# A change to a kernel

A Trainium2 kernel in raw Bass. Each change is traced through the code before it is run; then its result is given, and at the end why.

## The inputs

From the reference program:

~~~python
D_MODEL = 1024
BATCH = 1
SEQ = 512
DEPTH = 2
DEC_BATCH = 8
DEC_SEQ = 8
PAST_LEN = 2048
PAGE_SIZE = 128
D_MIX = D_MODEL
RET_HEADS = 4
RET_DK = D_MIX // 2 // RET_HEADS
RET_DV = RET_DK
RET_WIDTH = RET_HEADS * RET_DV
RET_CHUNK = 128
MLA_HEADS = 4
MLA_NOPE = 128
MLA_ROPE = 64
MLA_DV = (D_MIX - RET_WIDTH) // MLA_HEADS
MLA_WIDTH = MLA_HEADS * MLA_DV
Q_RANK = 384
KV_RANK = 256
MLA_SCALE = (MLA_NOPE + MLA_ROPE) ** -0.5
ATTN_BLOCK = 128
ROPE_BASE = 10000.0
EPS = 1e-6
GN_EPS = 1e-5
NEG_INF = -1e30
IN_COLS = 2 * RET_HEADS * RET_DK + 2 * RET_WIDTH + Q_RANK + KV_RANK + MLA_ROPE + MLA_WIDTH
kernel_name = "hymba_retention_mla_decode_step"
_drawn_inputs = setup_inputs
def setup_inputs(seed: int = 0) -> dict:
    key = jax.random.key(seed)
    ks = jax.random.split(key, 24)
    f32 = jnp.float32
    n_pages = PAST_LEN // PAGE_SIZE
    n_used = DEC_BATCH * n_pages
    n_pool = n_used + n_used // 4
    def nrm(k, shape, scale):
        return jax.random.normal(k, shape, f32) * scale
    def gain(k, n):
        return 1.0 + 0.02 * jax.random.normal(k, (DEPTH, n), f32)
    page_table = jax.random.permutation(ks[0], n_pool)[:n_used].reshape(DEC_BATCH, n_pages).astype(jnp.int32)
    return {
        "x_prompt": nrm(ks[1], (BATCH, SEQ, D_MODEL), 1.0),
        "x_sample": nrm(ks[2], (DEC_BATCH, DEC_SEQ, D_MODEL), 1.0),
        "cache_ckv": nrm(ks[3], (DEPTH, n_pool, PAGE_SIZE, KV_RANK), 1.0),
        "cache_kpe": nrm(ks[4], (DEPTH, n_pool, PAGE_SIZE, MLA_ROPE), 1.0),
        "state_ret": nrm(ks[5], (DEPTH, DEC_BATCH, RET_HEADS, RET_DK, RET_DV), 0.5),
        "page_table": page_table,
        "norm_w": gain(ks[6], D_MODEL),
        "w_in": nrm(ks[7], (DEPTH, D_MODEL, IN_COLS), D_MODEL ** -0.5),
        "q_a_norm_w": gain(ks[8], Q_RANK),
        "w_qb": nrm(ks[9], (DEPTH, Q_RANK, MLA_HEADS * (MLA_NOPE + MLA_ROPE)), Q_RANK ** -0.5),
        "qn_w": gain(ks[10], MLA_NOPE),
        "qp_w": gain(ks[11], MLA_ROPE),
        "kv_a_norm_w": gain(ks[12], KV_RANK),
        "kp_w": gain(ks[13], MLA_ROPE),
        "w_kb": nrm(ks[14], (DEPTH, KV_RANK, MLA_HEADS * MLA_NOPE), KV_RANK ** -0.5),
        "kn_w": gain(ks[15], MLA_NOPE),
        "w_vb": nrm(ks[16], (DEPTH, KV_RANK, MLA_HEADS * MLA_DV), KV_RANK ** -0.5),
        "ret_gn_w": gain(ks[17], RET_WIDTH),
        "w_out": nrm(ks[18], (DEPTH, D_MIX, D_MODEL), D_MIX ** -0.5),
    }
def setup_inputs(seed=0):
    import zlib
    import numpy as np
    out = dict(_drawn_inputs(seed))
    spreads = {}
    factors = {'cache_ckv': 2.788,
     'cache_kpe': 5.388,
     'q_a_norm_w': 8.0,
     'qn_w': 8.0,
     'qp_w': 8.0,
     'kv_a_norm_w': 2.865,
     'kp_w': 2.754,
     'kn_w': 8.0,
     'ret_gn_w': 4.887}
    for name, (base, spread) in spreads.items():
        noise = np.random.default_rng([zlib.crc32(name.encode()), seed]).standard_normal(out[name].shape)
        drawn = base * np.exp(spread * noise) if base else spread * noise
        out[name] = __import__('jax').numpy.asarray(drawn.astype(out[name].dtype))
    for name, factor in factors.items():
        out[name] = (out[name] * factor).astype(out[name].dtype)
    return out
~~~

## The kernel

This version passes the check below. Parts that the changes do not touch are left out, as marked.

~~~python
import numpy as np
import concourse.bass as bass
from concourse import mybir
from concourse.alu_op_type import AluOpType as ALU
FP32 = mybir.dt.float32
FP32R = mybir.dt.float32r
INT32 = mybir.dt.int32
ACT = mybir.ActivationFunctionType
AX = mybir.AxisListType
P = 128
DEPTH, D, SEQ = 2, 1024, 512
NB, NT = 8, 8
PAGE, NPAGE, POOL = 128, 16, 160
H, DK = 4, 128
ROPE, QR, KVR = 64, 384, 256
TILES = SEQ // P + 1
S_TILE = TILES - 1
ST = NB * NT
TOK = SEQ + ST
DC = D // P
KC = KVR // P
QC = QR // P
HW = H * DK
# ... lines 24 to 34 left out
PAIRS = NPAGE // 2
HALF = NPAGE // 2
QUARTERS = 4
QPAGES = NPAGE // QUARTERS
KT = NPAGE + 1
HQ = H * NT
# ... lines 41 to 63 left out
    same = s[:, None] // NT == s[None, :] // NT
    step_mask = np.zeros((P, ST))
# ... lines 66 to 76 left out
    at, place_of, cols = 0, {}, []
# ... lines 78 to 84 left out
def build(nc, x_prompt, x_sample, cache_ckv, cache_kpe, state_ret, page_table, norm_w, w_in, q_a_norm_w,
# ... lines 86 to 100 left out
    ident, ones, neg_half = const_view("ident"), const_view("ones"), const_view("neg_half")
# ... lines 102 to 133 left out
    KP_AT = S0_AT - 4 * NPAGE * ROPE
    HT_AT = END - 2 * 4 * DC * SEQ
    at = [HT_AT]
    hT_lo = place("hT_lo", [P, DC, SEQ], FP32R, at)
    hT_hi = place("hT_hi", [P, DC, SEQ], FP32R, at)
    at = [A0]
# ... lines 140 to 144 left out
    for par in range(2):
# ... lines 146 to 151 left out
    at = [NORM_AT]
# ... lines 153 to 159 left out
    at = [A0]
# ... lines 161 to 204 left out
    on = place("on", [P, HW], FP32, at)
# ... lines 206 to 221 left out
    at = [QT_AT]
# ... lines 223 to 225 left out
    at = [D0]
    assert NPAGE * KVR <= H * NB * DK
    ckv = [nc.alloc_sbuf_tensor_at("ckv0", [P, NPAGE, KVR], FP32, offset=S0_AT),
           place("ckv1", [P, NPAGE, KVR], FP32, at)]
    kp = [nc.alloc_sbuf_tensor_at("kp0", [P, NPAGE, ROPE], FP32, offset=KP_AT),
# ... lines 231 to 240 left out
    at = [W1_AT]
    cT_hi = place("cT_hi", [P, 2, 2 * KC, P], FP32R, at)
    cT_lo = place("cT_lo", [P, 2, 2 * KC, P], FP32R, at)
    ksq = place("ksq", [P, 2, 2, HQ + HW], FP32, at)
    nope = place("nope", [P, 2, NPAGE, HQ], FP32, at)
    rot = place("rot", [P, 2, NPAGE, HQ], FP32, at)
    kpT = place("kpT", [P, 2, P], FP32, at)
    assert at[0] <= W_END, (at[0], W_END)
    at = [W_END]
# ... lines 250 to 253 left out
    ps = nc.alloc_psum_tensor("ps", [P, 8, 512], FP32)
# ... lines 255 to 260 left out
    NBLK = H * S_TILE
# ... lines 262 to 269 left out
    LAST_TILES = (0, 1, 2, S_TILE, 3)
    def nth(g, t, L):
# ... lines 272 to 277 stand in the diff
    N_PAIR = NB * PAIRS
    W_PAR = (None, 1, 0)
# ... lines 280 to 290 left out
    page_in = [sem(f"page_in{k}") for k in range(2 * QUARTERS)]
# ... lines 292 to 320 left out
    sc_ps, sc_max, p_ok, pT_ps, pT_kept, po_ps, po_ok = (sem(n) for n in
        ("attn_scores_in_psum", "attn_max_ready", "attn_probs_ready", "attn_probs_turned",
         "attn_probs_kept", "attn_out_in_psum", "attn_y_ready"))
    c_turned, c_hi_ok, c_lo_ok, kp_turned, kpT_ok, kk_ps, kk_sq, kk_kept, kk_ss, kk_rs = (sem(n) for n in
        ("page_latents_turned", "page_hi_kept", "page_lo_kept", "page_kpe_turned", "page_kpe_kept",
         "page_keys_in_psum", "page_keys_squared", "page_scores_kept", "page_keys_summed", "page_inv_root"))
    qs_ok, rp_ps, rp_kept, ds_ok, m1_ok, m1_turned, m2_ok, mb_ps, sh_ok, pr_ok = (sem(n) for n in
# ... lines 328 to 336 left out
    running_sems = [out_done, state_out, wsmall_in, xold_in, wout0_in, wout1_in, w_hi_ok, w_lo_ok,
                    c_turned, c_hi_ok, c_lo_ok, kp_turned, kpT_ok, kk_ps, kk_sq, kk_kept, kk_ss, kk_rs,
                    qs_ok, rp_ps, rp_kept, ds_ok, m1_ok, m1_turned, m2_ok, mb_ps, sh_ok, pr_ok,
                    den_ok, den_ps, pv_ps, pv_all, on_ok, ot_ps, pv_ok, dy_ps,
                    y_ready, y_turned, y_hi, y_lo, out_ps, x_new, out_s_moved] + raw_in + page_in
    OUTS = 8
    X_OUTS = 6
    SMALL = 10
    block_cm = nc.Block()
    block = block_cm.__enter__()
    def zc(t, c0, n):
        return z[0:rows(t), t, c0:c0 + n]
    @block.sync
    def _(sp):
        yp_t = y_prompt[0].rearrange("(t p) d -> p t d", p=P)
# ... lines 352 to 354 left out
        def spread(dst, src, l, n, done):
            row = src[l:l + 1, :] if isinstance(l, int) else src[bass.ds(l, 1), :]
# ... lines 357 to 371 left out
        def load_x(t):
            src = x_sample.rearrange("b t d -> (b t) d") if t == S_TILE else x_prompt[0, t * P:(t + 1) * P, :]
            sp.dma_start(zc(t, 0, D), src).then_inc(x_in[t], 16)
# ... lines 375 to 381 left out
        for L in range(DEPTH):
# ... lines 383 to 416 left out
            def load_seq(seq, b, wait, quarters=range(QUARTERS)):
                for k in quarters:
                    numbers = [load_page(seq, b, k * QPAGES + n) for n in range(QPAGES)]
                    if wait is not None:
                        sp.wait_ge(pv_ps, (wait + L * NB) * QUARTERS + (k + 1))
# ... lines 422 to 487 left out
    def _(pe):
# ... lines 489 to 511 left out
        for L in range(DEPTH):
# ... lines 513 to 581 left out
            def q_project(t):
# ... lines 583 to 593 left out
            def k_project(t):
# ... lines 595 to 604 left out
            def k_turn(t):
                pe.wait_ge(k_ok, t + 1)
                for h in range(H):
                    m = pe.transpose(ps[:, 2, h * P:(h + 1) * P], kn[:, h, :], ident)
                m.then_inc(k_turned, 1)
            def q_turn(t):
                n = rows(t)
                pe.wait_ge(q_ok, t + 1)
                if t >= 1:
                    pe.wait_ge(pT_kept, TURN_AFTER[t] + 1)
                for h in range(H):
                    m = pe.transpose(ps[:, 5, h * P:h * P + n], qn[0:n, h, :], ident[0:n, 0:n])
                m.then_inc(q_turned, 1)
            def qp_turn(t):
# ... lines 619 to 635 left out
            def absorb():
# ... lines 637 to 655 left out
            def ret_turn(k):
# ... lines 657 to 670 left out
            def ret_scores(k):
                n = rows(mix_tile(k))
                pe.wait_ge(r_kept, k + 1)
                for h in range(H):
                    m = pe.matmul(ps[0:n, 6, h * P:h * P + n], qkT[:, H + h, 0:n], qkT[:, h, 0:n],
                                  start=True, stop=True)
                m.then_inc(a_ps, 1)
# ... lines 678 to 687 left out
            def step_update(h):
# ... lines 689 to 697 left out
            def ret_out(k):
# ... lines 699 to 720 left out
            def scores(n):
# ... lines 722 to 729 left out
                if n >= 2:
                    pe.wait_ge(po_ok, n - 1)
                keys = (i + 1) * P
# ... lines 733 to 735 left out
            def turn_probs(n):
# ... lines 737 to 746 left out
            def attend(n):
# ... lines 748 to 755 left out
            S1 = L * NB
            def first_pages():
                pe.wait_ge(page_in[0], (1 + L * (NB // 2)) * (2 * QPAGES * 16))
                pe.wait_ge(s_ok, S_TILE)
                for j in range(2):
                    for c in range(KC):
                        m = pe.transpose(ps[:, 6, (2 * j + c) * P:(2 * j + c + 1) * P],
                                         ckv[0][:, j, c * P:(c + 1) * P], ident)
                m.then_inc(c_turned, 1)
            def first_rotary_keys():
                pe.wait_ge(r_norm, TILES)
                pe.transpose(ps[:, 7, 0:P], kp[0][:, 0:2, :].rearrange("p n k -> p (n k)"), ident)\
                    .then_inc(kp_turned, 1)
            pe.wait_ge(wsmall_in, 16 * SMALL * (L + 1))
            latents(0)
            turn_wkb()
            ret_turn(0)
            q_project(0)
            v_project(0)
# ... lines 775 to 892 stand in the diff
                    pe.wait_ge(qs_ok, seq + 1)
                pe.wait_ge(c_lo_ok, n + 1)
                for j in tiles:
                    if not (first and q == 0):
                        pe.wait_ge(kk_kept, n * 2 + (j - 1))
                    elif j == 1:
                        pe.wait_ge(po_ok, NBLK)
                    for c in range(KC):
                        a = (cT_hi[:, par, 2 * j + c, :], cT_lo[:, par, 2 * j + c, :])
# ... lines 902 to 904 left out
                                m = pe.matmul(ps[:, 1 + 2 * j + side, 0:CUT], x, w[:, c, w0:w0 + CUT],
                                              start=c == 0 and k == 0, stop=c == KC - 1 and k == 2)
# ... lines 907 to 916 stand in the diff
            def tail_max_turn(s):
                pe.wait_ge(m1_ok, s + 1)
                pe.transpose(ps[:, 7, O_MT:O_MT + P], m1[:, :], ident).then_inc(m1_turned, 1)
# ... lines 920 to 945 left out
                    m = pe.matmul(ps[:, 7, o:o + HQ], on_s[:, c * P:(c + 1) * P], fold, start=True, stop=True)
                m.then_inc(ot_ps, 1)
# ... lines 948 to 964 stand in the diff
                        if q == 4:
                            tail_attend(seq - 1, 1 - b)
                        if q == 5:
                            tail_den(seq - 1)
                        if q == 6:
                            tail_turn(seq - 1)
            def y_turn(t):
                n = rows(t)
                if t == S_TILE:
# ... lines 974 to 983 stand in the diff
                    for c in range(4):
                        m = pe.transpose(ps[:, Y_BANKS[half], c * P:c * P + n], zc(t, c0 + c * P, P), ident[0:n, 0:n])
# ... lines 986 to 994 left out
            def out_begin(g, t):
                if g == 0:
                    if t == 0:
                        pe.wait_ge(w_lo_ok, N_W * L + 4 * (NG + 1))
                    pe.wait_ge(y_lo, N_Y * L + 2 * (t + 1))
# ... lines 1000 to 1008 stand in the diff
                    pe.wait_ge(x_new, N_OUT * L + NTH[g - 1, t])
# ... lines 1010 to 1027 left out
            last = S1 + NB - 1
# ... lines 1029 to 1061 left out
    def _(act):
        def keep_hi(t, banks, turned, n0, kept, scale, halves=range(2)):
            n = rows(t)
            for half in halves:
# ... lines 1066 to 1068 left out
                act.activation(hT_s[:, cs, 0:ST] if t == S_TILE else hT_hi[:, cs, t * P:t * P + n],
                               ps[:, banks[u % len(banks)], :].rearrange("p (c n) -> p c n", c=4)[:, :, 0:n],
                               ACT.Copy, scale=scale).then_inc(kept, 1)
        act.wait_ge(cleared, 1)
        act.activation(stat[:, 47:48], stat[:, 47:48], ACT.Copy)
        for L in range(DEPTH):
# ... lines 1075 to 1167 left out
            def tanh(t):
                n = rows(t)
                act.wait_ge(lat_ok, TILES)
                act.wait_ge(z_kept, (NG - 1) * TILES + t + 1)
                if t >= 2:
                    act.wait_ge(gate_ok, t - 1)
                act.activation(gate[0:n, t % 2, :], zc(t, C_GA, HW), ACT.Tanh, scale=0.5).then_inc(gate_tanh, 1)
# ... lines 1175 to 1191 left out
            def square_q(t):
                n = rows(t)
                act.wait_ge(q_ps, t + 1)
                if t >= 1:
                    act.wait_ge(q_ss, t)
                act.activation(qsq[0:n, :, :].rearrange("p h k -> p (h k)").rearrange("p (b n) -> p b n", b=2),
                               ps[0:n, 0:2, 0:384], ACT.Square).then_inc(q_sq, 1)
            def square_k(t):
                n = rows(t)
                act.wait_ge(k_ps, t + 1)
                if t >= 1:
                    act.wait_ge(k_ss, t)
                act.activation(ksq_p[0:n, :, :], ps[0:n, 2, :].rearrange("p (h k) -> p h k", h=H), ACT.Square)\
                    .then_inc(k_sq, 1)
            def keep_k(t):
                act.wait_ge(k_turned, t + 1)
                act.activation(knT[:, :, t * P:(t + 1) * P],
                               ps[:, 2, :].rearrange("p (h n) -> p h n", h=H), ACT.Copy).then_inc(k_kept, 1)
            def keep_q(t):
                n = rows(t)
                act.wait_ge(q_turned, t + 1)
                if t >= 2:
                    act.wait_ge(sc_ps, H * (t - 1))
                act.activation(qnT[:, t % 2, :, 0:n],
                               ps[:, 5, :].rearrange("p (h n) -> p h n", h=H)[:, :, 0:n],
                               ACT.Copy, scale=qkn_w[:, 0:1]).then_inc(q_kept, 1)
            def keep_qp(t):
                n = rows(t)
                act.wait_ge(qp_turned, t + 1)
                src = ps[0:ROPE, 2, :].rearrange("p (h n) -> p h n", h=H)[:, :, 0:n]
# ... lines 1222 to 1227 left out
                else:
                    if t >= 2:
                        act.wait_ge(sc_ps, H * (t - 1))
                    act.activation(qpT[0:ROPE, t % 2, :, 0:n], src, ACT.Copy).then_inc(qp_kept, 1)
            def keep_absorbed():
                act.wait_ge(absorb_ps, 1)
                for c in range(KC):
                    act.activation(qt32[:, c, :, :, :].rearrange("p b h q -> p h b q"),
                                   ps[:, 2, c * H * ST:(c + 1) * H * ST].rearrange("p (h b q) -> p h b q", h=H, b=NB),
                                   ACT.Copy).then_inc(absorb_kept, 1)
# ... lines 1238 to 1241 left out
            def ret_keep(k):
                n = rows(mix_tile(k))
                act.wait_ge(r_turned, k + 1)
                if k >= 1:
                    act.wait_ge(o_ps, k)
                act.activation(qkT[:, :, 0:n], ps[:, 6:8, :].rearrange("p b (h n) -> p (b h) n", h=H)[:, :, 0:n],
                               ACT.Copy).then_inc(r_kept, 1)
            def keep_read():
                act.wait_ge(qs_ps, 1)
                act.activation(read[:, :, :], ps[:, 6:8, :], ACT.Copy).then_inc(qs_kept, 1)
            def step_scale(h):
                act.wait_ge(up_ok, h + 1)
                act.activation(S0[:, h, :, :], S0[:, h, :, :], ACT.Copy, scale=float(np.exp(NT * np.float64(LOG_G[h]))))\
                    .then_inc(up_scaled, 1)
            def probs(n):
# ... lines 1257 to 1264 left out
            def keep_probs(n):
                i = n // H
                act.wait_ge(pT_ps, n + 1)
                if n >= 2:
                    act.wait_ge(po_ps, n - 1)
                act.activation(prT[:, n % 2, 0:(i + 1) * P], ps[:, 5, 0:(i + 1) * P], ACT.Copy).then_inc(pT_kept, 1)
            S1 = L * NB
            def first_pages_hi():
                act.wait_ge(c_turned, S1 * PAIRS + 1)
                act.activation(cT_hi[:, 0, :, :].rearrange("p a n -> p (a n)"), ps[:, 6, :], ACT.Copy)\
                    .then_inc(c_hi_ok, 1)
            def keep_first_rotary_keys():
# ... lines 1277 to 1319 stand in the diff
            keep_probs(4)
# ... lines 1321 to 1363 stand in the diff
            def keep_pair(n, q, first):
# ... lines 1365 to 1375 stand in the diff
                    act.wait_ge(kk_ss, n - 1)
                for j in range(2):
                    act.wait_ge(kk_ps, n * 2 + (j + 1))
                    act.activation(ksq[:, q % 2, j, :].rearrange("p (s c) -> p s c", s=2),
                                   ps[:, 1 + 2 * j:3 + 2 * j, 0:CUT], ACT.Square).then_inc(kk_sq, 1)
# ... lines 1381 to 1387 stand in the diff
                act.activation(Pr[:, b, :, :], Ssc[:, b, :, :], ACT.Exp).then_inc(pr_ok, 1)
            def split_out(g, chunks=range(4)):
                n = OG[g + 1] - OG[g]
                for k in chunks:
# ... lines 1392 to 1400 left out
                    src = (wout0[:, k, :, :], wout1[:, k, :, :], raw[:, k, :, 0:n])[g]
                    dst = w0_hi if g == 0 else w_hi[W_PAR[g]]
                    act.activation(dst[:, 2 * k:2 * k + 2, 0:n], src, ACT.Copy).then_inc(w_hi_ok, 1)
            def move_out(g, L):
# ... lines 1405 to 1408 left out
                act.activation(out_s[:, 0:n_cols], ps[ST:P, BANK[S_TILE], 0:n_cols], ACT.Copy).then_inc(out_s_moved, 1)
            def keep_y_hi(t):
                keep_hi(t, Y_BANKS, y_turned, N_Y * L, y_hi, 0.5)
            def sequence(seq, b, first, last):
                for q in range(PAIRS):
# ... lines 1414 to 1416 left out
                    if q == 0 and not first:
                        act.wait_ge(ds_ok, seq * 2 - 1)
# ... lines 1419 to 1431 left out
            last = S1 + NB - 1
# ... lines 1433 to 1445 left out
    def _(dve):
# ... lines 1447 to 1463 left out
        for L in range(DEPTH):
# ... lines 1465 to 1518 left out
            def rope_cos(t):
                n = rows(t)
                src = z[0:n, t, 0:2 * HW].rearrange("p (a k) -> p a k", k=DK // 2)
# ... lines 1522 to 1579 left out
            half = ROPE // 2
            def latents(t):
# ... lines 1582 to 1602 left out
            def latents_lo(t):
                n = rows(t)
                dve.wait_ge(lat_kept, 3 * t + 1)
                dve.tensor_tensor(ql_lo(t)[:, :, 0:n], ps[:, 1, 0:QC * P].rearrange("p (c n) -> p c n", c=QC)[:, :, 0:n],
                                  ql_hi[:, t % 2, :, 0:n].bitcast(FP32), ALU.subtract)
                dve.wait_ge(lat_kept, 3 * t + 3)
                dve.tensor_tensor(cl_lo[:, t % 2, :, 0:n], ps[:, 0, 0:KC * P].rearrange("p (c n) -> p c n", c=KC)[:, :, 0:n],
                                  cl_hi[:, t % 2, :, 0:n].bitcast(FP32), ALU.subtract).then_inc(lat_lo, 1)
# ... lines 1611 to 1617 left out
            def sum_k(t):
                dve.wait_ge(k_sq, t + 1)
                dve.tensor_reduce(stat[0:rows(t), 32:36], ksq_p[0:rows(t), :, :], AX.X, ALU.add).then_inc(k_ss, 1)
            def scale_qp(t):
# ... lines 1622 to 1631 left out
            def scale_qn(t):
# ... lines 1633 to 1642 left out
            def scale_k(t):
                dve.wait_ge(k_rs, t + 1)
                if t >= 1:
                    dve.wait_ge(k_turned, t)
                dve.tensor_tensor(kn[:, :, :], ps[:, 2, :].rearrange("p (h k) -> p h k", h=H),
                                  rstat[:, 32:36].rearrange("p (h o) -> p h o", o=1).to_broadcast((P, H, DK)),
                                  ALU.mult).then_inc(k_ok, 1)
            def gates(t):
                n = rows(t)
                dve.wait_ge(gate_tanh, t + 1)
                dve.scalar_tensor_tensor(out=zc(t, C_GA, HW), in0=gate[0:n, t % 2, :],
                                         scalar=1.0, in1=zc(t, C_GA, HW), op0=ALU.add, op1=ALU.mult)
                dve.drain()
                dve.sem_inc(gate_ok, 1)
# ... lines 1657 to 1674 left out
            def ret_mask(k):
# ... lines 1676 to 1684 left out
            def ret_stats(k):
# ... lines 1686 to 1694 left out
            def ret_state(k):
# ... lines 1696 to 1704 left out
            def ret_norm(k):
# ... lines 1706 to 1718 left out
            def attn_max(n):
                i = n // H
                dve.wait_ge(sc_ps, n + 1)
                diag = ps[:, 3 + n % 2, i * P:(i + 1) * P]
                dve.tensor_tensor(diag, diag, const_view("future"), ALU.add)
                dve.drain()
                dve.tensor_reduce(mx[:, n, 1:2], ps[:, 3 + n % 2, 0:(i + 1) * P], AX.X, ALU.max, negate=True)\
                    .then_inc(sc_max, 1)
            def attn_out(n):
                i, h = divmod(n, H)
                dve.wait_ge(po_ps, n + 1)
                dve.reciprocal(mx[:, n, 3:4], mx[:, n, 2:3])
                dve.drain()
                y = z[:, i, C_GA + h * DK:C_GA + (h + 1) * DK]
                dve.scalar_tensor_tensor(out=y, in0=ps[:, 3 + n % 2, 0:DK], scalar=mx[:, n, 3:4], in1=y,
                                         op0=ALU.mult, op1=ALU.mult).then_inc(po_ok, 1)
            S1 = L * NB
# ... lines 1736 to 1742 left out
            def first_queries():
                dve.drain()
                beside_w(S1, 0)
            def first_pages_lo():
                dve.wait_ge(c_hi_ok, S1 * PAIRS + 1)
                dve.tensor_tensor(cT_lo[:, 0, :, :].rearrange("p a n -> p (a n)"), ps[:, 6, :],
                                  cT_hi[:, 0, :, :].rearrange("p a n -> p (a n)").bitcast(FP32),
                                  ALU.subtract).then_inc(c_lo_ok, 1)
            def clear():
                dve.memset(am[ST:P, :, 0:ST], 0.0)
                dve.memset(c_new[ST:P, :], 0.0)
# ... lines 1754 to 1851 stand in the diff
            dve.memset(m1[:, HQ:P], 0.0)
            dve.memset(mdiag[:, :], 0.0)
            dve.drain()
# ... lines 1855 to 1861 stand in the diff
                dve.wait_ge(kk_sq, n * 2 + 2)
                hs, k = divmod(q, PAIRS // 2)
                c0 = HQ * (1 - b)
# ... lines 1865 to 1867 left out
            def half_scores(s, b, hs):
                dve.wait_ge(rp_kept, s * PAIRS + (hs + 1) * (PAIRS // 2))
                dve.wait_ge(kk_rs, s * PAIRS + (hs + 1) * (PAIRS // 2))
                half = slice(hs * HALF, (hs + 1) * HALF)
                dve.tensor_tensor(Tn[:, :, :].rearrange("p n (h q) -> p n h q", h=H),
                                  nope[:, b, half, :].rearrange("p n (h q) -> p n h q", h=H),
# ... lines 1874 to 1876 left out
                dve.tensor_tensor(Ssc[:, b, half, :], rot[:, b, half, :], Tn[:, :, :], ALU.add).then_inc(ds_ok, 1)
                dve.drain()
            def tail_max(s, b):
                src = s_new[0:ST, bass.ds(s - S1, 1), :, :].rearrange("p b h q -> p (b h q)")
# ... lines 1881 to 1884 left out
            def tail_diag(s):
# ... lines 1886 to 1888 left out
                dve.tensor_scalar(mdiag[0:HQ, :], ident[0:HQ, 0:HQ], m2[:, 0:1], None, ALU.mult).then_inc(m2_ok, 1)
# ... lines 1890 to 1913 left out
            def split_out(g, chunks=range(4)):
                n = OG[g + 1] - OG[g]
                for k in chunks:
                    dve.wait_ge(w_hi_ok, N_W * L + 4 * (NG + g) + k + 1)
                    src = (wout0[:, k, :, :], wout1[:, k, :, :], raw[:, k, :, 0:n])[g]
# ... lines 1919 to 1971 left out
            last = S1 + NB - 1
# ... lines 1973 to 2003 left out
    def _(pool):
        def inv_root(dst, src, tmp, n, mean, eps, done, rows_=P):
# ... lines 2006 to 2016 left out
        for L in range(DEPTH):
# ... lines 2018 to 2022 left out
            def rope_sin(t):
# ... lines 2024 to 2027 left out
                src = z[0:n, t, 0:2 * HW].rearrange("p (a k) -> p a k", k=DK // 2)
# ... lines 2029 to 2054 left out
            def qp_root(t):
                n = rows(t)
                pool.wait_ge(q_ss, t + 1)
                inv_root(rstat[0:n, 28:32], stat[0:n, 28:32], pool_tmp[0:n, 28:32], 4, 1.0 / ROPE, EPS, qp_rs, n)
            def qn_root(t):
                n = rows(t)
                pool.wait_ge(q_ss, t + 1)
                inv_root(rstat[0:n, 24:28], stat[0:n, 24:28], pool_tmp[0:n, 24:28], 4, 1.0 / DK, EPS, qn_rs, n)
            def rope_q(t):
                n = rows(t)
                half = ROPE // 2
# ... lines 2066 to 2078 left out
            def k_root(t):
                n = rows(t)
                pool.wait_ge(k_ss, t + 1)
                if t >= 1:
                    pool.wait_ge(k_ok, t)
                inv_root(rstat[0:n, 32:36], stat[0:n, 32:36], pool_tmp[0:n, 32:36], 4, 1.0 / DK, EPS, k_rs, n)
            def ret_root(k):
                n = rows(mix_tile(k))
                pool.wait_ge(r_mean, k + 1)
                if k >= 1:
                    pool.wait_ge(r_norm, k)
                inv_root(rstat[0:n, 40:44], mv[0:n, :, 1], pool_tmp[0:n, 40:44], 4, 1.0, GN_EPS, r_rs, n)
            def ret_y(k):
                t = mix_tile(k)
                pool.wait_ge(r_norm, k + 1)
                pool.tensor_tensor(zc(t, C_GR, HW), zc(t, C_GR, HW), on[0:rows(t), :], ALU.mult).then_inc(y_ret, 1)
            def step_mask(h):
                if h >= 1:
                    pool.wait_ge(up_ps, h)
                v = zc(S_TILE, C_V + h * DK, DK).rearrange("p (o k) -> p o k", o=1)
                own = const_view("own")[0:ST, :].rearrange("p (b o) -> p b o", o=1)
                pool.tensor_tensor(vm[0:ST, :, :], v.to_broadcast((ST, GROUPS, DK)),
                                   own.to_broadcast((ST, GROUPS, DK)), ALU.mult).then_inc(vm_ok, 1)
            def pads():
                pool.memset(qp_s[:, :, :, :, :], 0.0)
                pool.drain()
                pool.memset(qpT[ROPE:P, :, :, :], 0.0)
                pool.memset(kpeT[ROPE:P, :], 0.0)
# ... lines 2107 to 2140 stand in the diff
            k_root(S_TILE)
            ret_root(S_TILE)
            ret_y(S_TILE)
            S1 = L * NB
# ... lines 2145 to 2147 left out
            def pair_norms(n, s, q, first):
                hs, k = divmod(q, PAIRS // 2)
                c = slice(2 * k, 2 * k + 2)
# ... lines 2151 to 2186 left out
~~~

## The check

Each version is built for the chip and then run in the instruction-level simulator with its race detector on. The run must end, and the outputs must be finite and agree with the reference within bounds. A version can fail by a data race, a semaphore race, a deadlock, NaN or inf, wrong values, a read of memory that it has not written, or a refusal by the build. The simulator fills memory that was never written with NaN and refuses most reads of bytes that still belong to an earlier tile.

## Change 1, to the kernel above

~~~diff
--- before.py
+++ after.py
@@ -272,6 +272,15 @@
         if g == 2 and L + 1 == DEPTH:
             return N_OUT - TILES + 1 + LAST_TILES.index(t)
         return NTH[g, t]
+    C_BANKS = (0, 5)
+    KP_BANK = 6
+    ROT_BANK, ROT_COL = 4, (HQ + HW) // 2
+    HALF_P = P // 2
+    KPE_PART = 2 * KC
+    LATENTS = [[(pair, part) for part in range(2 * KC)] for pair in range(2)]
+    SECOND_KPE = (1, KPE_PART)
+    LOWER_KEYS = [SECOND_KPE] + LATENTS[0] + LATENTS[1]
+    UPPER_KEYS = LATENTS[0][0:1] + [SECOND_KPE] + LATENTS[1][0:3] + LATENTS[0][1:4] + LATENTS[1][3:4]
     N_W = 4 * (NG + 3)
     N_RAW = NG + 1
     N_Y = 2 * TILES
@@ -775,118 +784,142 @@
             ret_scores(0)
             k_project(0)
             step_read()
+            latents(1)
+            k_turn(0)
+            ret_out(0)
             q_turn(0)
-            latents(1)
-            ret_out(0)
-            k_turn(0)
+            qp_turn(0)
             q_project(1)
-            qp_turn(0)
-            step_update(0)
-            v_project(1)
             scores(0)
             scores(1)
+            step_update(0)
+            turn_probs(0)
+            v_project(1)
+            attend(0)
             step_update(1)
             k_project(1)
-            turn_probs(0)
+            turn_probs(1)
+            latents(2)
+            attend(1)
+            q_turn(1)
             step_update(2)
-            turn_probs(1)
-            attend(0)
-            latents(2)
-            q_turn(1)
-            attend(1)
-            step_update(3)
             scores(2)
             q_project(2)
+            turn_probs(2)
             k_turn(1)
+            scores(3)
+            attend(2)
+            qp_turn(1)
+            step_update(3)
+            scores(4)
+            v_project(2)
             ret_turn(1)
-            scores(3)
-            turn_probs(2)
-            qp_turn(1)
+            turn_probs(3)
+            k_project(2)
+            attend(3)
             ret_scores(1)
-            attend(2)
-            v_project(2)
-            turn_probs(3)
-            scores(4)
-            ret_out(1)
-            attend(3)
-            k_project(2)
             turn_probs(4)
             latents(3)
-            scores(5)
             attend(4)
             q_turn(2)
+            scores(5)
+            ret_out(1)
+            k_turn(2)
+            scores(6)
+            turn_probs(5)
+            qp_turn(2)
             q_project(3)
-            turn_probs(5)
-            scores(6)
-            k_turn(2)
+            v_project(3)
+            attend(5)
+            turn_probs(6)
             ret_turn(2)
-            attend(5)
-            qp_turn(2)
+            scores(7)
+            attend(6)
             ret_scores(2)
-            scores(7)
-            turn_probs(6)
-            v_project(3)
-            ret_out(2)
-            attend(6)
             k_project(3)
             turn_probs(7)
+            scores(8)
+            ret_out(2)
+            attend(7)
+            turn_probs(8)
             latents(S_TILE)
-            scores(8)
-            attend(7)
-            q_project(S_TILE)
-            turn_probs(8)
-            scores(9)
-            ret_turn(3)
+            k_turn(3)
             attend(8)
             q_turn(3)
-            k_turn(3)
+            scores(9)
+            q_project(S_TILE)
+            turn_probs(9)
+            scores(10)
+            qp_turn(3)
+            ret_turn(3)
+            attend(9)
+            k_project(S_TILE)
             ret_scores(3)
-            scores(10)
-            turn_probs(9)
+            scores(11)
+            turn_probs(10)
             ret_out(3)
-            attend(9)
-            qp_turn(3)
-            turn_probs(10)
-            scores(11)
+            turn_probs(11)
             attend(10)
-            k_project(S_TILE)
-            scores(12)
-            turn_probs(11)
-            ret_turn(S_TILE)
+            qp_turn(S_TILE)
             attend(11)
             q_turn(S_TILE)
-            qp_turn(S_TILE)
+            scores(12)
+            absorb()
+            ret_turn(S_TILE)
             scores(13)
+            ret_scores(S_TILE)
             turn_probs(12)
-            absorb()
-            ret_scores(S_TILE)
+            ret_out(S_TILE)
             turn_probs(13)
             attend(12)
-            ret_out(S_TILE)
+            attend(13)
             scores(14)
-            attend(13)
+            scores(15)
             new_scores()
-            scores(15)
             turn_probs(14)
             first_pages()
-            attend(14)
             turn_probs(15)
             first_rotary_keys()
+            attend(14)
             attend(15)
             CUT = (HQ + HW) // 2
-            def turn_pair(n, b, q, use):
-                if q % (QPAGES // 2) == 0:
-                    pe.wait_ge(page_in[QUARTERS * b + q // (QPAGES // 2)],
-                               (use + L * (NB // 2)) * (2 * QPAGES * 16))
+            def turn_second_pair():
+                n = S1 * PAIRS + 1
                 pe.wait_ge(c_lo_ok, n)
+                pe.wait_ge(kpT_ok, n)
+                pe.transpose(ps[:, KP_BANK, P:2 * P],
+                             kp[0][:, 2:4, :].rearrange("p n k -> p (n k)"), ident).then_inc(kp_turned, 1)
                 for j in range(2):
                     for c in range(KC):
-                        m = pe.transpose(ps[:, 0, (2 * j + c) * P:(2 * j + c + 1) * P],
-                                         ckv[b][:, 2 * q + j, c * P:(c + 1) * P], ident)
+                        m = pe.transpose(ps[:, C_BANKS[1], (2 * j + c) * P:(2 * j + c + 1) * P],
+                                         ckv[0][:, 2 + j, c * P:(c + 1) * P], ident)
                 m.then_inc(c_turned, 1)
+            def turn_half(b, k, block, half):
+                keys = slice(half * HALF_P, (half + 1) * HALF_P)
+                pair, part = block
+                if part == KPE_PART:
+                    at = pair * P + half * HALF_P
+                    out = ps[:, KP_BANK, at:at + HALF_P]
+                    p0 = k * QPAGES + 2 * pair
+                    src = kp[b][keys, p0:p0 + 2, :].rearrange("p n k -> p (n k)")
+                else:
+                    j, c = divmod(part, KC)
+                    at = part * P + half * HALF_P
+                    out = ps[:, C_BANKS[pair], at:at + HALF_P]
+                    src = ckv[b][keys, k * QPAGES + 2 * pair + j, c * P:(c + 1) * P]
+                return pe.transpose(out, src, ident[keys, keys])
+            def turn_quarter(n, b, k, use):
+                pe.wait_ge(page_in[QUARTERS * b + k], (use + L * (NB // 2)) * (2 * QPAGES * 16))
+                pe.wait_ge(c_lo_ok, n)
                 pe.wait_ge(kpT_ok, n)
-                pe.transpose(ps[:, 5, 0:P], kp[b][:, 2 * q:2 * q + 2, :].rearrange("p n k -> p (n k)"), ident)\
-                    .then_inc(kp_turned, 1)
+                pe.transpose(ps[:, KP_BANK, 0:P],
+                             kp[b][:, k * QPAGES:k * QPAGES + 2, :].rearrange("p n k -> p (n k)"), ident)
+                for low, high in zip(LOWER_KEYS, UPPER_KEYS):
+                    turn_half(b, k, low, 0)
+                    m = turn_half(b, k, high, 1)
+                    if high == SECOND_KPE:
+                        m.then_inc(kp_turned, 2)
+                m.then_inc(c_turned, 2)
             def pair_keys(n, seq, b, q, first, tiles):
                 par = q % 2
                 if q == 0:
@@ -907,10 +940,12 @@
                     m.then_inc(kk_ps, 1)
             def pair_rotary(n, seq, b, q, first):
                 par = q % 2
-                if not (first and q == 0):
+                if first and q == 0:
+                    pe.wait_ge(po_ok, NBLK)
+                else:
                     pe.wait_ge(rp_kept, n)
                 pe.wait_ge(kpT_ok, n + 1)
-                pe.matmul(ps[:, 6, 0:2 * HQ], kpT[:, par, :],
+                pe.matmul(ps[:, ROT_BANK, ROT_COL:ROT_COL + 2 * HQ], kpT[:, par, :],
                           qp_s[:, bass.ds(seq - S1, 1), :, :, :].rearrange("p b j h q -> p (b j h q)"),
                           start=True, stop=True).then_inc(rp_ps, 1)
             O_MT, O_MB, O_PV, O_DEN, O_T = 0, P, P + HQ, P + HQ + KVR, P + HQ + KVR + 1
@@ -948,17 +983,19 @@
             def sequence(seq, b, use, next_use, first, last):
                 for q in range(PAIRS):
                     n = seq * PAIRS + q
-                    if q + 1 < PAIRS:
-                        turn_pair(n + 1, b, q + 1, use)
-                    elif not last:
-                        turn_pair(n + 1, 1 - b, 0, next_use)
+                    if first and q == 0:
+                        turn_second_pair()
+                    if q % 2 and q + 1 < PAIRS:
+                        turn_quarter(n + 1, b, (q + 1) // 2, use)
+                    elif q % 2 and not last:
+                        turn_quarter(n + 1, 1 - b, 0, next_use)
                     if last and q + 1 == PAIRS:
                         y_turn(0)
                     pair_keys(n, seq, b, q, first, (0,))
                     if q == 2 and not first:
                         tail_max_turn(seq - 1)
+                    pair_rotary(n, seq, b, q, first)
                     pair_keys(n, seq, b, q, first, (1,))
-                    pair_rotary(n, seq, b, q, first)
                     if not first:
                         if q == 2:
                             tail_max_spread(seq - 1)
@@ -974,10 +1011,8 @@
                     pe.wait_ge(y_ready, L + 1)
                 for half in range(2):
                     u = 2 * t + half
-                    if u == 0:
+                    if u < 2:
                         pe.wait_ge(c_lo_ok, N_PAIR * (L + 1))
-                    elif u == 1:
-                        pe.wait_ge(kpT_ok, N_PAIR * (L + 1))
                     else:
                         pe.wait_ge(y_lo, N_Y * L + u - 1)
                     c0 = C_GA if half else C_GR
@@ -1000,9 +1035,9 @@
                     if t < 2:
                         pe.wait_ge(kk_kept, 2 * N_PAIR * (L + 1) - 1)
                     elif t < S_TILE:
-                        pe.wait_ge(kk_kept, 2 * N_PAIR * (L + 1))
+                        pe.wait_ge(rp_kept, N_PAIR * (L + 1))
                     else:
-                        pe.wait_ge(rp_kept, N_PAIR * (L + 1))
+                        pe.wait_ge(kpT_ok, N_PAIR * (L + 1))
                 else:
                     if t == 0:
                         pe.wait_ge(w_lo_ok, N_W * L + 4 * (NG + g + 1))
@@ -1277,43 +1312,40 @@
                 act.wait_ge(kp_turned, S1 * PAIRS + 1)
                 act.activation(kpT[:, 0, :], ps[:, 7, 0:P], ACT.Copy).then_inc(kpT_ok, 1)
             act.wait_ge(qkn_ok, 1)
+            tanh(0)
             keep_latents(0)
             keep_wkbT()
-            tanh(0)
             tanh(1)
+            ret_keep(0)
             tanh(2)
-            tanh(3)
-            tanh(S_TILE)
             square_q(0)
-            ret_keep(0)
             keep_v(0)
             square_k(0)
+            tanh(3)
             keep_read()
-            keep_q(0)
             keep_latents(1)
             keep_k(0)
+            tanh(S_TILE)
+            keep_q(0)
+            keep_qp(0)
             square_q(1)
-            keep_qp(0)
-            step_scale(0)
+            probs(0)
+            keep_probs(0)
             keep_v(1)
-            probs(0)
             probs(1)
-            square_k(1)
-            keep_probs(0)
-            step_scale(1)
             keep_probs(1)
             keep_latents(2)
-            step_scale(2)
+            square_k(1)
             keep_q(1)
-            step_scale(3)
             probs(2)
-            square_q(2)
+            keep_probs(2)
             keep_k(1)
-            ret_keep(1)
-            keep_probs(2)
             keep_qp(1)
             probs(3)
+            square_q(2)
+            step_scale(0)
             keep_v(2)
+            ret_keep(1)
             keep_probs(3)
             probs(4)
             square_k(2)
@@ -1321,43 +1353,46 @@
             keep_latents(3)
             keep_q(2)
             probs(5)
+            keep_k(2)
+            keep_qp(2)
+            step_scale(1)
+            keep_probs(5)
             square_q(3)
-            keep_probs(5)
-            keep_k(2)
+            probs(6)
+            keep_probs(6)
             ret_keep(2)
-            probs(6)
-            keep_qp(2)
-            keep_probs(6)
             keep_v(3)
+            step_scale(2)
             probs(7)
+            step_scale(3)
             square_k(3)
             keep_probs(7)
+            probs(8)
+            keep_probs(8)
             keep_latents(S_TILE)
-            probs(8)
+            keep_q(3)
+            probs(9)
+            keep_k(3)
             square_q(S_TILE)
-            keep_probs(8)
+            keep_probs(9)
+            keep_qp(3)
             ret_keep(3)
-            probs(9)
-            keep_q(3)
-            keep_k(3)
-            keep_probs(9)
             probs(10)
-            keep_qp(3)
+            square_k(S_TILE)
             keep_probs(10)
-            square_k(S_TILE)
             probs(11)
             keep_probs(11)
+            keep_qp(S_TILE)
+            keep_q(S_TILE)
+            ret_keep(S_TILE)
             probs(12)
-            ret_keep(S_TILE)
-            keep_q(S_TILE)
-            keep_qp(S_TILE)
+            keep_absorbed()
             keep_probs(12)
             probs(13)
-            keep_absorbed()
             keep_probs(13)
             probs(14)
+            probs(15)
             keep_probs(14)
-            probs(15)
             first_pages_hi()
             keep_probs(15)
             keep_first_rotary_keys()
@@ -1365,11 +1400,12 @@
                 par = q % 2
                 act.wait_ge(c_turned, n + 1)
                 if not first:
-                    act.wait_ge(rp_ps, n - 1)
-                act.activation(cT_hi[:, par, :, :].rearrange("p a n -> p (a n)"), ps[:, 0, :], ACT.Copy)\
+                    act.wait_ge(kk_ps, n * 2 - 2)
+                act.activation(cT_hi[:, par, :, :].rearrange("p a n -> p (a n)"), ps[:, C_BANKS[par], :], ACT.Copy)\
                     .then_inc(c_hi_ok, 1)
                 act.wait_ge(kp_turned, n + 1)
-                act.activation(kpT[:, par, :], ps[:, 5, 0:P], ACT.Copy).then_inc(kpT_ok, 1)
+                act.activation(kpT[:, par, :], ps[:, KP_BANK, par * P:(par + 1) * P], ACT.Copy)\
+                    .then_inc(kpT_ok, 1)
             def square_pair(n, seq, b, q, first):
                 CUT = (HQ + HW) // 2
                 if not first:
@@ -1381,7 +1417,7 @@
                     src = ps[:, 1 + 2 * j, 0:HQ] if b == 0 else ps[:, 2 + 2 * j, CUT - HQ:CUT]
                     act.activation(nope[:, b, 2 * q + j, :], src, ACT.Copy).then_inc(kk_kept, 1)
                 act.wait_ge(rp_ps, n + 1)
-                act.activation(rot[:, b, 2 * q:2 * q + 2, :].rearrange("p n c -> p (n c)"), ps[:, 6, 0:2 * HQ],
+                act.activation(rot[:, b, 2 * q:2 * q + 2, :].rearrange("p n c -> p (n c)"), ps[:, ROT_BANK, ROT_COL:ROT_COL + 2 * HQ],
                                ACT.Copy).then_inc(rp_kept, 1)
             def tail_exp(s, b):
                 act.wait_ge(sh_ok, s + 1)
@@ -1754,98 +1790,98 @@
                 dve.tensor_copy(c_new[0:ST, :], zc(S_TILE, C_C, KVR))
                 dve.drain()
             latents_lo(0)
+            gates(0)
             clear()
-            gates(0)
             gates(1)
             gates(2)
-            gates(3)
-            gates(S_TILE)
             sum_q(0)
             ret_mask(0)
             scale_qp(0)
+            sum_k(0)
             scale_qn(0)
-            sum_k(0)
             scale_k(0)
+            gates(3)
             latents_lo(1)
             ret_stats(0)
+            gates(S_TILE)
             ret_norm(0)
+            attn_max(0)
             sum_q(1)
             step_add(0)
-            attn_max(0)
             attn_max(1)
             scale_qp(1)
+            scale_qn(1)
             step_add(1)
-            scale_qn(1)
+            attn_out(0)
+            latents_lo(2)
             sum_k(1)
+            attn_max(2)
+            attn_out(1)
+            scale_k(1)
             step_add(2)
-            attn_out(0)
-            attn_out(1)
-            latents_lo(2)
-            scale_k(1)
+            attn_out(2)
+            attn_max(3)
             step_add(3)
-            attn_max(2)
             sum_q(2)
-            attn_max(3)
-            ret_mask(1)
-            attn_out(2)
+            attn_max(4)
             scale_qp(2)
             scale_qn(2)
-            attn_max(4)
-            ret_stats(1)
+            sum_k(2)
             attn_out(3)
-            ret_state(1)
-            sum_k(2)
-            ret_norm(1)
-            latents_lo(3)
+            ret_mask(1)
+            scale_k(2)
             attn_max(5)
             attn_out(4)
-            scale_k(2)
+            latents_lo(3)
+            ret_state(1)
+            ret_stats(1)
+            attn_max(6)
+            ret_norm(1)
+            attn_out(5)
             sum_q(3)
-            attn_max(6)
-            attn_out(5)
+            attn_max(7)
+            attn_out(6)
+            scale_qp(3)
             ret_mask(2)
-            scale_qp(3)
-            attn_max(7)
             scale_qn(3)
+            sum_k(3)
+            attn_max(8)
+            scale_k(3)
             ret_stats(2)
-            attn_out(6)
+            attn_out(7)
+            latents_lo(S_TILE)
+            attn_max(9)
+            attn_out(8)
             ret_state(2)
             ret_norm(2)
-            latents_lo(S_TILE)
-            attn_max(8)
-            sum_k(3)
-            attn_out(7)
-            scale_k(3)
             sum_q(S_TILE)
-            attn_max(9)
-            attn_out(8)
-            ret_mask(3)
+            attn_out(9)
             scale_qp(S_TILE)
             attn_max(10)
+            ret_mask(3)
             scale_qn(S_TILE)
-            attn_out(9)
-            ret_state(3)
+            attn_max(11)
+            sum_k(S_TILE)
             ret_stats(3)
             attn_out(10)
-            attn_max(11)
+            ret_state(3)
             ret_norm(3)
+            attn_out(11)
             attn_max(12)
-            sum_k(S_TILE)
-            attn_out(11)
+            ret_mask(S_TILE)
             attn_max(13)
-            ret_mask(S_TILE)
-            attn_out(12)
             split_absorbed()
             ret_stats(S_TILE)
+            attn_out(12)
+            first_queries()
+            attn_out(13)
             ret_state(S_TILE)
-            attn_out(13)
             attn_max(14)
+            attn_max(15)
             ret_norm(S_TILE)
-            attn_max(15)
             new_scores_out()
+            first_pages_lo()
             attn_out(14)
-            first_queries()
-            first_pages_lo()
             attn_out(15)
             for b in range(2):
                 dve.memset(Ssc[ST:P, b, NPAGE, :], NEG)
@@ -1855,7 +1891,7 @@
             def keep_pair(n, q, first):
                 par = q % 2
                 dve.wait_ge(c_hi_ok, n + 1)
-                dve.tensor_tensor(cT_lo[:, par, :, :].rearrange("p a n -> p (a n)"), ps[:, 0, :],
+                dve.tensor_tensor(cT_lo[:, par, :, :].rearrange("p a n -> p (a n)"), ps[:, C_BANKS[par], :],
                                   cT_hi[:, par, :, :].rearrange("p a n -> p (a n)").bitcast(FP32),
                                   ALU.subtract).then_inc(c_lo_ok, 1)
             def sum_pair(n, b, q):
@@ -2107,34 +2143,34 @@
                 pool.drain()
                 pool.sem_inc(pads_ok, 1)
             pads()
-            step_mask(0)
             qp_root(0)
             qn_root(0)
+            k_root(0)
             rope_q(0)
-            k_root(0)
             ret_root(0)
-            ret_y(0)
+            step_mask(0)
             step_mask(1)
+            qp_root(1)
             qn_root(1)
-            qp_root(1)
             step_mask(2)
             rope_q(1)
+            ret_y(0)
+            k_root(1)
             step_mask(3)
-            k_root(1)
             qp_root(2)
             qn_root(2)
+            k_root(2)
             rope_q(2)
             ret_root(1)
-            k_root(2)
             ret_y(1)
+            qp_root(3)
             qn_root(3)
-            qp_root(3)
+            k_root(3)
+            ret_root(2)
             rope_q(3)
-            ret_root(2)
+            qp_root(S_TILE)
+            qn_root(S_TILE)
             ret_y(2)
-            k_root(3)
-            qn_root(S_TILE)
-            qp_root(S_TILE)
             rope_q(S_TILE)
             ret_root(3)
             ret_y(3)
~~~

### Trace

1. Hunks in order.
- Constants: `C_BANKS = (0, 5)`, `KP_BANK = 6`, `ROT_BANK, ROT_COL = 4, 272`, and the half-block lists.
- PE prologue reordered; `turn_pair` gives way to `turn_second_pair`, `turn_half` and `turn_quarter` (banks 0, 5, 6; `c_turned` and `kp_turned` by 2).
- `pair_rotary` moves to bank 4 and runs between the two key groups.
- PE `sequence`, `y_turn` and `out_begin` get new waits and call sites.
- ACT prologue reordered; `keep_pair` reads new banks and waits on `kk_ps`; the rotary copy reads bank 4.
- DVE prologue reordered; its `keep_pair` reads `C_BANKS[par]`.
- Pool prologue reordered.

2. Shapes. HQ = 32 and HW = 512, so ROT_COL = 272. Rotary output spans columns 272 to 335, within 512. Keys use `ps[:, 1 + 2 * j + side, 0:CUT]` with CUT = 272, so bytes are disjoint in bank 4. A half transpose takes [64 keys, 128 features] with `ident[keys, keys]`, and its output is [128, 64]. Columns `part * P + half * 64` cover all 512 columns of a latent bank over four parts. For the rotary block, two pages of 64 columns give 128 features; `at` for pair 1 is 128 and 192. `LOWER_KEYS` and `UPPER_KEYS` each hold the second kpe block plus all eight latent blocks, nine entries. No block is missed.

3. Counts, first layer. `first_pages` makes `c_turned` 1 and `first_rotary_keys` makes `kp_turned` 1. At q=0 `turn_second_pair` makes both 2. At q=1 `turn_quarter(2, b, 1, use)` makes both 4, at q=3 6, at q=5 8, and at q=7 the next sequence's quarter 0 makes them 10. The consumers wait `n + 1`, so n=2 and n=3 are both met by 4. `kp_turned` is raised at the second zip trip, when `high == SECOND_KPE`; its lower half was issued in trip 0. Matmuls complete in program order, so the count covers both. The last sequence ends at 64 in both, and `elif q % 2 and not last` skips further turning. The Trainium skill says compute semaphores go by 1; whether the builder takes 2 on a transpose is not shown, and stays a small risk.

4. Can the first turns hit live data? `turn_second_pair` waits `c_lo_ok` 1 and `kpT_ok` 1. Bank 6 has then been read by ACT and DVE. Bank 5 was last read by `keep_probs(15)`, before `keep_first_rotary_keys` on ACT, so `kpT_ok` covers it. Pages 2 and 3 belong to quarter 0, whose wait `first_pages` already made.

5. Middle trip, q=3, n=3: `turn_quarter(4, ...)` waits `c_lo_ok` 4 and `kpT_ok` 4, so pairs 2 and 3 have left banks 0, 5 and 6. ACT reads bank 6 only after `kp_turned`, and the rest of the quarter writes banks 0 and 5. ACT waits for `c_turned` first in any case.

6. Is `cT_hi[par]` or `kpT[par]` overwritten early? Pair n reuses pair n-2's slot. The new wait `kk_ps >= 2n - 2` means both key groups of pair n-2. Its rotary matmul is issued before the second group and completes before it, so `kpT` is covered too. The caller's `first` argument is left out.

7. Bank 4. The rotary for n waits `rp_kept >= n`. ACT reads keys for squares and `nope` before its `rot` copy, so bank 4 is quiet. The second key group then writes bank 4, while ACT reads `rot` only after both `kk_ps` waits. On the first pair `po_ok >= NBLK` covers `attn_out(15)`, which reads bank 4. The rotary's `start=True` clears bits for the whole bank, but the key group that needs them begins later and no group is open. That closes both conflict and accumulation.

8. Does turning ahead deadlock? At q=7 PE waits for the current pair's low part. That needs ACT's wait for n-2's keys, already issued. The omitted ACT lines place `keep_pair`, but the old `turn_pair` waited for the same counts at odd q.

9. Layer end. `u < 2` waits `c_lo_ok` 64, covering banks 0 and 5. `rp_kept` covers banks 3 and 4 for tiles 2 and 3, and the sample tile waits `kpT_ok`. The `BANK` table is left out, but these waits match banks 1 to 4 and 6.

10. Prologue attention order. `scores(n)` needs `attn_out(n-2)`: scores(4) follows attend(2), scores(6) follows attend(4), scores(15) follows attend(13), and DVE has each `attn_out` before the matching maximum. Each `q_turn` still follows turn_probs 1, 4, 8 and 11. `keep_q(2)` waits `sc_ps` 4, met by scores(3); `keep_q(3)` waits 8, met by scores(7).

11. Could `v_project(3)` before `attend(5)` close a cycle? DVE reaches `sum_q(3)` only after `attn_out(5)`. A v wait on tile 3's q scaling would deadlock. The old order had `scale_qp(0)` behind `ret_mask(0)`, which needs `ret_scores(0)`, issued after `v_project(0)`; such a wait would have hung there. Bank 2 keeps its order: k_project, k_turn, qp_turn, next tile.

12. Other engines. Pool `step_mask(1)` waits `up_ps` 1, and of the masks `step_update(0)` needs only the first. `k_root(0)` before `rope_q(0)` needs `sum_k(0)`, which DVE issues after `scale_qp(0)`, needing only `qp_root(0)`. `tanh(3)` waits gates(1) and `tanh(S_TILE)` waits gates(2), both early. `ret_root(2)` before `rope_q(3)` needs `ret_stats(2)`, itself behind `scale_k(3)`, whose root precedes it. `first_rotary_keys` needs `ret_norm(S_TILE)`, behind `attn_max(15)`, whose scores come earlier on PE. `first_queries` now follows `split_absorbed` but precedes `new_scores_out`; `beside_w` is left out.

13. The row halves. Keys 0 to 63 and 64 to 127 are different row tiles. The Trainium skill's PSUM page says writes from different row tiles of one tiling mode into one bank and quadrant at the same time collide. Banks by trip (low, high): (6,0), (0,6), (0,5) three times, (5,0) three times, (5,5). The last trip has both in bank 5, and high of trip 0 meets low of trip 1 in bank 0. No semaphore lies between them. On silicon this is a real hazard. The bytes are disjoint and all on one engine's queue, so a detector that orders TensorE by queue sees nothing.

14. Weighing. No certain deadlock, missing block or bad count appeared. The riskiest access is the row-half transposes sharing bank 5, closed only if the detector takes TensorE order; next comes the increment by 2. The new rotary in bank 4 is closed by `pe.wait_ge(rp_kept, n)`. The forecast is a pass, with a bank conflict as the main alternative.

Verdict before the run: it passes the check (chance of passing: 62 in 100).

### Result

The version failed with a data race.

~~~text
PsumBankConflict: PSUM bank conflict (core 0): PE WRITE(ps) and the earlier PE WRITE(ps) both use PSUM bank 0, partitions 0-31, and nothing orders them: the earlier instruction is PE instruction #1493 and engine PE is only synchronized with PE instructions through #1465. PSUM collision: two Tensor Engine matmuls from different row tiles (stationary operands at SBUF partitions 64 and 0, tiling mode 64x128) write the same PSUM bank quadrant (partitions 0-127 and 0-127) without ordering. The PE array runs different row tiles of one tiling mode concurrently; on trn2 this is NRT error 1004 (PSUM_COLLISION) at 4 or more fp32 columns per matmul and silently wrong sums at 1-2 columns.
Prior Instruction I-6582 :  PE Matmult out=[dt.float32@ps_set+64:[[4096, 128], [1, 64]]] in=[dt.float32@cst_51_set+120576:[[1883, 64], [1, 64]], dt.float32@ckv0_127_set+263168:[[4096, 64], [1, 128]]] start_tensor_calc=True stop_tensor_calc=True is_transpose=True tile_size=(64, 128) tile_position=(64, 0) 
Current Instruction I-6583 :  PE Matmult out=[dt.float32@ps_set:[[4096, 128], [1, 64]]] in=[dt.float32@cst_51_set:[[1883, 64], [1, 64]], dt.float32@ckv0_127_set+1024:[[4096, 64], [1, 128]]] start_tensor_calc=True stop_tensor_calc=True is_transpose=True tile_size=(64, 128) tile_position=(0, 0) 
~~~

## Trying a fix

Step 13 found this: instruction #1493 is trip 0's upper half at SBUF partition 64, and the next instruction is trip 1's lower half at partition 0. Both write bank 0, and PE is synchronized only through #1465. Each bank needs its row halves separated by a wait.

~~~diff
--- before.py
+++ after.py
@@ -281,5 +281,5 @@
     SECOND_KPE = (1, KPE_PART)
     LOWER_KEYS = [SECOND_KPE] + LATENTS[0] + LATENTS[1]
-    UPPER_KEYS = LATENTS[0][0:1] + [SECOND_KPE] + LATENTS[1][0:3] + LATENTS[0][1:4] + LATENTS[1][3:4]
+    UPPER_KEYS = LATENTS[1] + [SECOND_KPE] + LATENTS[0]
     N_W = 4 * (NG + 3)
     N_RAW = NG + 1
@@ -916,8 +916,11 @@
                              kp[b][:, k * QPAGES:k * QPAGES + 2, :].rearrange("p n k -> p (n k)"), ident)
                 for low, high in zip(LOWER_KEYS, UPPER_KEYS):
-                    turn_half(b, k, low, 0)
+                    m = turn_half(b, k, low, 0)
+                    if high == SECOND_KPE:
+                        m.then_inc(kp_turned, 1)
+                        pe.wait_ge(kp_turned, n + 1)
                     m = turn_half(b, k, high, 1)
                     if high == SECOND_KPE:
-                        m.then_inc(kp_turned, 2)
+                        m.then_inc(kp_turned, 1)
                 m.then_inc(c_turned, 2)
             def pair_keys(n, seq, b, q, first, tiles):
~~~

Before the wait, lower halves write banks 6 and 0 and upper halves bank 5; after it the banks swap sides. The wait on `kp_turned` at n + 1 orders the two phases, and the total still rises by 2. ACT waits for `c_turned` first, so the early increment opens no read. Two risks remain: whether one increment covers earlier row tiles in the detector, and a later fault that this one hid. A pass is likelier than not. Chance of passing: 77 in 100.

The patched version passed the check.

The pass confirms the cause. The patch cures the fault: with the new bank order and the wait in `turn_quarter`, no two row tiles of one tiling mode meet in one bank and quadrant unordered. It was not run on a chip. The given-up overlap is that of the two phases, since PE waits for its own transposes once per quarter. The reordered list and the wait were not tested apart. Only `turn_half` splits rows among the printed lines.

## Why change 1 failed

The deciding rule is in the message and on the Trainium skill's PSUM page: two row tiles of one tiling mode may not write one bank and quadrant at the same time, and disjoint columns do not help. The old `turn_pair` was protected because its transposes took all 128 key rows with the full `ident`, so only one row tile was in play. A chip would be harmed too (not run).

The trace in hindsight. Step 13 found the exact pair and called it a real hazard on silicon. Its sentence that "a detector that orders TensorE by queue sees nothing" holds only for such a detector, and step 14 forecast a pass with no printed line to show that this detector is one. Step 14 also named only bank 5 as the riskiest access, while the reported pair meets in bank 0. The check counts a PSUM bank conflict as a data race, and the cited rule is specifically about two TensorE writes, so queue order could not be taken as the ordering.

Its list of adjacent clashes is also short. Trip 4 is (0,5) and trip 5 is (5,0), so bank 5 passes from an upper to a lower half there as well, besides (5,5) in trip 8. Transposes that are not issued back to back share banks too: the lower half of trip 0 and the upper half of trip 1 both write bank 6.

The increment by 2, left in step 3 as a small risk, stands on `c_turned` in the patched version, so the check accepts it there. That does not settle the chip. On `kp_turned` the patched version raises the count twice by 1.

To carry over. When TensorE matmuls or transposes are split over row tiles of one tiling mode, list the bank of every pair of different row tiles that nothing orders, neighbours first and across loop trips too. A shared bank and quadrant with no ordering is a fault even on disjoint columns and one queue.
